# A change to a kernel

A Trainium2 kernel in raw Bass. Each change is traced through the code before it is run; then its result is given, and at the end why.

## The inputs

From the reference program:

~~~python
D_MODEL = 1024
BATCH = 1
SEQ = 256
DEPTH = 2
N_HEADS = 16
HEAD_DIM = D_MODEL // N_HEADS
NSA_KV_HEADS = 4
NSA_GROUP = N_HEADS // NSA_KV_HEADS
CMP_BLOCK = 32
CMP_STRIDE = 16
CMP_HIDDEN = 256
SEL_BLOCK = 64
SEL_TOPK = 16
WINDOW = 512
NSA_QBLOCK = 64
FOX_QBLOCK = 128
D_FF = int(round(8 * D_MODEL / 3 / 256)) * 256
N_BUCKETS = 32
MAX_DISTANCE = 128
N_A_LAYERS = DEPTH // 2
N_B_LAYERS = DEPTH - N_A_LAYERS
HD = N_HEADS * HEAD_DIM
KVD = NSA_KV_HEADS * HEAD_DIM
NSA_IN = HD + 6 * KVD + 3 * N_HEADS
EPS = 1e-6
NEG_INF = -1e30
SEL_FORCE = 1e4
kernel_name = 'yoco_nsa_fox_macaron_trunk'
_drawn_inputs = setup_inputs
def setup_inputs(seed: int = 0) -> dict:
    key = jax.random.key(seed)
    ks = jax.random.split(key, 17)
    nrm = jax.random.normal
    f32 = jnp.float32
    x = nrm(ks[0], (BATCH, SEQ, D_MODEL), f32)
    norm_g = 1.0 + 0.05 * nrm(ks[1], (DEPTH, 3, D_MODEL), f32)
    ffn_w_in = nrm(ks[2], (DEPTH, 2, D_MODEL, 2 * D_FF), f32) * D_MODEL ** -0.5
    ffn_w_out = nrm(ks[3], (DEPTH, 2, D_FF, D_MODEL), f32) * D_FF ** -0.5
    nsa_w_in = nrm(ks[4], (N_A_LAYERS, D_MODEL, NSA_IN), f32) * D_MODEL ** -0.5
    nsa_cmp_pos = 0.5 * nrm(ks[5], (N_A_LAYERS, 2, CMP_BLOCK, HEAD_DIM), f32)
    nsa_cmp_w1 = nrm(ks[6], (N_A_LAYERS, 2, CMP_BLOCK * HEAD_DIM, CMP_HIDDEN), f32) * (CMP_BLOCK * HEAD_DIM) ** -0.5
    nsa_cmp_w2 = nrm(ks[7], (N_A_LAYERS, 2, CMP_HIDDEN, HEAD_DIM), f32) * CMP_HIDDEN ** -0.5
    nsa_w_out = nrm(ks[8], (N_A_LAYERS, HD, D_MODEL), f32) * HD ** -0.5
    rel_bias = 0.5 * nrm(ks[9], (N_BUCKETS, N_HEADS), f32)
    kv_norm_g = 1.0 + 0.05 * nrm(ks[10], (D_MODEL,), f32)
    fox_w_kvf = jnp.concatenate([nrm(ks[11], (D_MODEL, 2 * HD), f32) * D_MODEL ** -0.5,
                                 0.1 * nrm(ks[12], (D_MODEL, N_HEADS), f32) * D_MODEL ** -0.5], axis=1)
    fox_b_f = 4.0 + 0.5 * nrm(ks[13], (N_HEADS,), f32)
    fox_w_q = nrm(ks[14], (N_B_LAYERS, D_MODEL, HD), f32) * D_MODEL ** -0.5
    fox_w_out = nrm(ks[15], (N_B_LAYERS, HD, D_MODEL), f32) * HD ** -0.5
    final_g = 1.0 + 0.05 * nrm(ks[16], (D_MODEL,), f32)
    return {'x': x, 'norm_g': norm_g, 'ffn_w_in': ffn_w_in, 'ffn_w_out': ffn_w_out,
            'nsa_w_in': nsa_w_in, 'nsa_cmp_pos': nsa_cmp_pos, 'nsa_cmp_w1': nsa_cmp_w1,
            'nsa_cmp_w2': nsa_cmp_w2, 'nsa_w_out': nsa_w_out, 'rel_bias': rel_bias,
            'kv_norm_g': kv_norm_g, 'fox_w_kvf': fox_w_kvf, 'fox_b_f': fox_b_f,
            'fox_w_q': fox_w_q, 'fox_w_out': fox_w_out, 'final_g': final_g}
def setup_inputs(seed=0):
    import zlib
    import numpy as np
    out = dict(_drawn_inputs(seed))
    spreads = {}
    factors = {'kv_norm_g': 4.158}
    for name, (base, spread) in spreads.items():
        noise = np.random.default_rng([zlib.crc32(name.encode()), seed]).standard_normal(out[name].shape)
        drawn = base * np.exp(spread * noise) if base else spread * noise
        out[name] = __import__('jax').numpy.asarray(drawn.astype(out[name].dtype))
    for name, factor in factors.items():
        out[name] = (out[name] * factor).astype(out[name].dtype)
    return out
~~~

## The kernel

This version passes the check below. Parts that the changes do not touch are left out, as marked.

~~~python
import math
from contextlib import ExitStack
import numpy as np
import concourse.bass as bass
from concourse import mybir
F32 = mybir.dt.float32
F32R = mybir.dt.float32r
BF16 = mybir.dt.bfloat16
ALU = mybir.AluOpType
ACT = mybir.ActivationFunctionType
AX = mybir.AxisListType
P = 128
SEQ, D = 256, 1024
NT = SEQ // P
KT = D // P
H, DH = 16, 64
G = 4
KVD = G * DH
DFF = 2816
FC = 256
NJ = DFF // FC
# ... lines 22 to 29 left out
SCALE = DH ** -0.5
# ... lines 31 to 35 left out
U_NSA = U_FFN0 + FFN_UNITS
U_CMP = [U_NSA + 6, U_NSA + 10]
U_NSAQ = [U_NSA + 8, U_NSA + 12]
U_NSA_OUT = U_NSA + 14
U_FFN1 = U_NSA_OUT + 4
U_KV = U_FFN1 + FFN_UNITS
U_FFN2 = U_KV + 8
U_FOXQ = U_FFN2 + FFN_UNITS
U_FOX_OUT = U_FOXQ + 4
U_FFN3 = U_FOX_OUT + 4
U_END = U_FFN3 + FFN_UNITS
U_FFN = [U_FFN0, U_FFN1, U_FFN2, U_FFN3]
# ... lines 48 to 54 left out
    before = ADD_BEFORE[name]
# ... lines 56 to 65 left out
def yoco_trunk(nc, x, norm_g, ffn_w_in, ffn_w_out, nsa_w_in, nsa_cmp_pos, nsa_cmp_w1, nsa_cmp_w2,
               nsa_w_out, rel_bias, kv_norm_g, fox_w_kvf, fox_b_f, fox_w_q, fox_w_out, final_g, out):
    ctx = ExitStack()
    with ctx:
# ... lines 70 to 86 left out
        qT = sb("qT", [P, H // 2, SEQ])
        nat = sb("nat", [P, 5120])
        kblk = sb("kblk", [P, 2, 8, SEQ])
        bias = sb("bias", [P, H, SEQ])
# ... lines 91 to 96 left out
        w2k = sb("w2k", [P, 2, 2, DH])
        w2v = sb("w2v", [P, 2, DH])
# ... lines 99 to 107 left out
        epst = sb("epst", [P, 1])
        half_sq = sb("half_sq", [P, 2 * NT])
        junk = sb("junk", [P, 3])
# ... lines 111 to 127 left out
        vd = nat[:, 4096:5120].rearrange("p (t a n) -> p t a n", t=NT, a=2)
        kf = nat[:, 0:2048].rearrange("p (t n) -> p t n", t=NT)
        vf = nat[:, 2048:4096].rearrange("p (t n) -> p t n", t=NT)
# ... lines 131 to 141 left out
        decay0 = low[:, :].rearrange("p (h n) -> p h n", h=H)
# ... lines 143 to 163 left out
        acc = [ps(f"acc{i}") for i in range(4)]
# ... lines 165 to 202 left out
        s_rt = sem("round_turned")
        s_ra = sem("round_copied_act")
        s_rd = sem("round_copied_dve")
# ... lines 206 to 220 left out
        s_sc = sem("cmp_scores")
# ... lines 222 to 226 left out
        s_co = sem("cmp_values")
        s_cog = sem("cmp_gated")
        s_qk = sem("scores")
# ... lines 230 to 247 left out
        s_decay = sem("decay_ready")
# ... lines 249 to 260 left out
        def _(sp):
# ... lines 262 to 299 left out
            for xk in range(2):
# ... lines 301 to 305 left out
                matrix(nsa_w_in[0], U_NSAQ[xk], [xk * CW])
            matrix(nsa_w_out[0], U_NSA_OUT, [0, CW])
# ... lines 308 to 311 left out
            matrix(fox_w_out[0], U_FOX_OUT, [0, CW])
# ... lines 313 to 320 left out
        def _(pe):
# ... lines 322 to 349 left out
            def unit(b, c, half, banks):
                u = b + 2 * c + half
                unit_in(u % RING, half, banks, u + 1)
# ... lines 353 to 408 left out
            def ffn(f, following=None):
                b, n0, h0 = U_FFN[f], NJ * f, (NJ + 1) * f
# ... lines 411 to 419 left out
                hidden_turn(2 * (n0 + 1))
                with pe.Fori(1, NJ - 1) as j:
# ... lines 422 to 430 left out
                    hidden_turn(2 * j + 2 * n0 + 2)
                    out_part(slot, 1, 1).then_inc(s_used, 1)
                u = b + 3 * (NJ - 1) - 1
                for t in range(NT):
                    for half in range(2):
                        pe.wait_ge(s_lo, u + half + 1)
                        mm = rows4((u + half) % RING, half, t, inb[t][:, :])
                        if t == NT - 1:
                            mm.then_inc(s_used, 1)
                            if half == 0:
                                pe.wait_ge(s_glo, h0 + NJ - 1)
                                hidden_turn(2 * (n0 + NJ) - 1, [0])
# ... lines 443 to 450 left out
                hidden_turn(2 * (n0 + NJ), [1])
# ... lines 452 to 463 left out
            def round_(r, parts):
                if r % 12 >= 2:
                    pe.wait_ge(s_ra, r - 1)
                    pe.wait_ge(s_rd, r - 1)
# ... lines 468 to 477 left out
            def scores(n, kidx, p):
                s1, s0 = acc[2 * (n % 2)], acc[2 * (n % 2) + 1]
                pe.matmul(s1[:, :], qT[:, p, P:2 * P], kblk[:, :, kidx, :], start=True,
                          stop=True).then_inc(s_qk, 1)
                pe.matmul(s0[:, 0:2 * P], qT[:, p, 0:P], kblk[:, :, kidx, 0:P], start=True,
                          stop=True).then_inc(s_qk, 1)
            def turn_probs(n, n_first):
                pe.wait_ge(s_exp, 4 * n + 4)
                if n > n_first:
                    pe.wait_ge(s_pta, n)
                    pe.wait_ge(s_ptd, n)
                for h in range(2):
                    parts = [h * P, 2 * P + h * SEQ, 2 * P + h * SEQ + P]
                    for i, c in enumerate(parts):
                        mm = pe.transpose(tb[h][:, i * P:(i + 1) * P], probs[:, n % 2, c:c + P],
                                          ident[:, :])
                    mm.then_inc(s_pt, 1)
            def values(n, n_first, v):
                pe.wait_ge(s_pta, n + 1)
                pe.wait_ge(s_ptd, n + 1)
                if n > n_first:
                    pe.wait_ge(s_on, n)
                for h in range(2):
                    o = inb[0]
                    mm = pe.matmul(o[:, h * DH:(h + 1) * DH], pT[:, n % 2, h, 0:P], v(0, h),
                                   start=True, stop=True)
                    for k in range(2):
                        mm = pe.matmul(o[:, P + h * DH:P + (h + 1) * DH],
                                       pT[:, n % 2, h, (1 + k) * P:(2 + k) * P], v(k, h),
# ... lines 507 to 520 stand in the diff
            def turn_o(g, first):
                if g:
                    pe.wait_ge(s_olo, first + g)
                if first:
                    pe.wait_ge(s_on, 16 + 2 * g + 2)
                else:
                    pe.wait_ge(s_oadd, 2 * g + 2)
                for i in range(2):
                    for t in range(NT):
                        p = 2 * g + i
                        mm = pe.transpose(inb[1][:, i * SEQ + t * P:i * SEQ + (t + 1) * P],
                                          xn[:, t, p * P:(p + 1) * P], ident[:, :])
                mm.then_inc(s_ot, 1)
            def project_first(b, first):
                pe.wait_ge(s_lo, b + 1)
                pe.wait_ge(s_olo, first + 2)
                rows4(b % RING, 0, 0, acc[0][:, :])
            def project_out(b, first, following):
                rows4(b % RING, 0, 1, acc[1][:, :]).then_inc(s_used, 1)
# ... lines 540 to 561 left out
            unit(U_NSA, 1, 0, acc[0:2])
# ... lines 563 to 565 left out
            unit(U_NSA, 1, 1, acc[0:2])
# ... lines 567 to 570 left out
            unit(U_NSA, 2, 0, inb)
# ... lines 572 to 579 left out
            unit(U_NSA, 2, 1, inb)
# ... lines 581 to 595 left out
                    mm = pe.transpose(inb[0][:, (2 * xk + c) * GN:(2 * xk + c + 1) * GN],
                                      hid[:, xk, c * P:(c + 1) * P], ident[0:GN, 0:GN])
                mm.then_inc(s_hidt, 1)
            pe.wait_ge(s_flo, 1)
            compress(0, 0)
            copied(3)
            kv_round(6, 3, 0)
            kv_round(7, 3, 2)
            compress(0, 1)
            pe.wait_ge(s_gate, 1)
            unit(U_NSAQ[0], 0, 0, acc[2:4])
            unit(U_NSAQ[0], 0, 1, acc[2:4])
            turn_hidden(0)
            pe.wait_ge(s_flo, 2)
            compress(1, 0)
            copied(4)
            pair_round(8, xn, 0)
            pair_round(9, xn, 1)
# ... lines 614 to 622 stand in the diff
                              start=c == 0, stop=c == 1)
                for e in range(2):
                    for c in range(2):
                        mm = pe.matmul(inb[1][0:HN, 64 + e * DH:64 + (e + 1) * DH],
                                       hidv_rows[:, c, e * HN:(e + 1) * HN], w2v[:, c, :],
                                       start=c == 0, stop=c == 1)
# ... lines 629 to 636 stand in the diff
                mm.then_inc(s_sc, 1)
            def cmp_turn():
                pe.wait_ge(s_cp, 1)
                for t in range(NT):
                    for e in range(2):
                        c0 = (t * H + 8 * e) * NCMP
                        mm = pe.transpose(inb[1][0:HN, (2 * t + e) * P:(2 * t + e + 1) * P],
                                          pc[:, c0:c0 + HN], ident[:, :])
                mm.then_inc(s_cpt, 1)
            def cmp_values(c):
                t, e = CMP_PIECES[c]
                if c == 0:
                    pe.wait_ge(s_cpc, 1)
                else:
# ... lines 651 to 669 stand in the diff
            ffn(1, "kv")
            first_chunk(U_KV, inb, "kv")
            pe.wait_ge(s_tailw, 4)
            pe.wait_ge(s_rstd_h, 1)
            for t in range(NT):
                pe.matmul(acc[3][0:H, t * P:(t + 1) * P], rstd_h[:, t, :], ident[:, :], start=True, stop=True)
            tail(H)
            unit(U_KV, 1, 0, acc[0:2])
            unit(U_KV, 1, 1, acc[0:2])
            copied(6)
            pair_round(12, kf, 0)
            pair_round(13, kf, 1)
            unit(U_KV, 2, 0, inb)
            copied(7)
            pair_round(14, kf, 2)
            pair_round(15, kf, 3)
            unit(U_KV, 2, 1, inb)
            pe.wait_ge(s_neg, 1)
            for t in range(NT):
                mm = pe.transpose(acc[2][:, t * H:(t + 1) * H], rfl[:, t * P:(t + 1) * P],
                                  ident[0:H, 0:H])
            mm.then_inc(s_ct, 1)
            def kv_banks_free():
                rounds_copied(16)
                pe.wait_ge(s_cq, 1)
            last_chunk(U_KV + 6, acc[0:2], "ffn2", kv_banks_free)
            ffn(2, "fox")
            first_chunk(U_FOXQ, acc[0:2], "fox")
            unit(U_FOXQ, 1, 0, inb)
# ... lines 699 to 713 stand in the diff
        @block.scalar
        def _(act):
            def hi(u):
                if u >= U_END:
                    return
                act.wait_ge(s_raw[u % RING], 32 * (u // RING + 1))
                if u >= RING:
                    act.wait_ge(s_used, u - RING + 1)
                act.copy(whi[u % RING][:, :], raw[u % RING][:, :]).then_inc(s_hi, 1)
            def hi_loop(u, j):
                act.wait_ge(s_raw[u % RING], 32 * (j - 1) + 32 * (u // RING + 1))
                act.wait_ge(s_used, 3 * (j - 1) + u - RING + 1)
                act.copy(whi[u % RING][:, :], raw[u % RING][:, :]).then_inc(s_hi, 1)
            def squares(name, t):
                if name == "ffn0":
                    act.wait_ge(s_x[t], 16)
                else:
                    act.wait_ge(s_xadd, max(added(name, t, 0), added(name, t, 1)))
                act.activation(xn[:, t, :], xs[:, t, :], ACT.Square,
                               accum_out=ss[:, t:t + 1]).then_inc(s_sumsq, 1)
            def rms(name):
                act.wait_ge(s_sumsq, NT * NORMS.index(name) + NT)
                act.activation(ss[:, NT:2 * NT], ss[:, 0:NT], ACT.Sqrt, bias=epst[:, :],
# ... lines 737 to 801 left out
                hidden_last_hi(h0 + NJ + 1, 1)
            def chunk_q(bank, c, used):
                act.wait_ge(s_used, used)
                act.mul(xn[:, 0, c * CW:(c + 1) * CW], bank[:, :], rstd_q[:, :]).then_inc(s_nat_a, 1)
            def lower(r, dst):
                act.wait_ge(s_rt, r + 1)
                act.copy(dst, tb[r % 2][0:DH, :]).then_inc(s_ra, 1)
            def q_half(r, i):
                act.wait_ge(s_rt, r + 1)
                act.copy(qT[:, 2 * i, :], tb[r % 2][:, 0:SEQ]).then_inc(s_ra, 1)
            def exps(n):
                act.wait_ge(s_nmax, n + 1)
                for i in range(4):
                    t, h = divmod(i, 2)
                    c0, w = (h * P, P) if t == 0 else (2 * P + h * SEQ, SEQ)
                    act.activation(probs[:, n % 2, c0:c0 + w], probs[:, n % 2, c0:c0 + w], ACT.Exp,
                                   bias=nmx[:, n % 4, i:i + 1],
                                   accum_out=lsum[:, n % 4, i:i + 1]).then_inc(s_exp, 1)
            def pt_copy(n):
# ... lines 821 to 828 stand in the diff
                    if i in between:
                        between[i]()
            for i, (dst, src) in enumerate([
                    (work[0:48, 0:P], norm_g.rearrange("l n (k p) -> (l n k) p", p=P)),
                    (work[48:56, 0:P], kv_norm_g.rearrange("(k p) -> k p", p=P)),
                    (work[0:32, P:2 * P], nsa_cmp_pos.rearrange("l x (t c) d -> (l x t) (c d)", c=2)),
                    (rel_s[:, :], rel_bias)]):
                act.dma_start(dst, src).then_inc(s_small[i], 16)
            act.wait_ge(s_const, 1)
            act.mul(junk[:, 2:3], epst[:, :], 1.0)
            act.wait_ge(s_setup, 1)
            turned_half("ffn0", 0, 0)
            act.wait_ge(s_raw[0], 32)
            act.copy(whi[0][:, 0:UNIT // 2], raw[0][:, 0:UNIT // 2]).then_inc(s_half0, 1)
            act.copy(whi[0][:, UNIT // 2:UNIT], raw[0][:, UNIT // 2:UNIT]).then_inc(s_hi, 1)
            turned_half("ffn0", 0, 1)
            hi(1)
            squares("ffn0", 0)
            squares("ffn0", 1)
# ... lines 848 to 857 left out
            act.mul(kd[:, 0, 0:2].rearrange("p k g u d -> p (k g) u d"),
                    inb[0][:, :].rearrange("p (g d) -> p g d", d=DH).unsqueeze(2)
                    .broadcast_to([P, 8, 2, DH]), rstd[:, 0:1]).then_inc(s_nat_a, 1)
            hi(U_NSA + 4)
            def kv_copy(bank, kind, a, used):
                act.wait_ge(s_used, used)
                act.mul(kd[:, 0, kind], bank[:, 0:KVD].rearrange("p (g d) -> p g d", d=DH).unsqueeze(2)
                        .broadcast_to([P, G, 2, DH]), rstd[:, 0:1])
                act.mul(vd[:, 0, a, :], bank[:, KVD:2 * KVD], rstd[:, 0:1]).then_inc(s_nat_a, 1)
            def even_tokens(r):
                act.wait_ge(s_rt, r + 1)
                act.copy(k2[0:DH, r // 2, 2 * (r % 2):2 * (r % 2) + 2, :],
                         tb[r % 2][0:DH, :].rearrange("p (g m s) -> p g m s", g=2, s=2)[:, :, :, 0]
                         ).then_inc(s_ra, 1)
# ... lines 872 to 907 left out
            for r in range(2):
                lower(4 + r, kblk[0:DH, 0, 2 * r:2 * r + 2, :])
            hi(U_NSA + 7)
            kv_copy(inb[0], 3, 1, U_NSA + 6)
            hi(U_NSA + 8)
            for r in range(2):
                lower(6 + r, kblk[0:DH, 0, 4 + 2 * r:6 + 2 * r, :])
            hi(U_NSA + 9)
            window_hi(1)
            hi(U_NSA + 10)
            cmp_silu(0)
            hi(U_NSA + 11)
            chunk_q(acc[2], 0, U_NSA + 10)
            cmp_hidden_copy(0)
            hi(U_NSA + 12)
            q_half(8, 0)
            q_half(9, 1)
            hi(U_NSA + 13)
# ... lines 926 to 934 stand in the diff
                act.wait_ge(s_csh, 1)
                act.activation(pc, pc, ACT.Exp).then_inc(s_cexp, 1)
            def cmp_copy():
                act.wait_ge(s_cpt, 1)
                act.copy(pcT.rearrange("p c n -> p (c n)"), inb[1][0:HN, :]).then_inc(s_cpc, 1)
            items(0, 16, {2: cmp_exp, 5: cmp_copy, 11: lambda: o_hi(0, 0), 13: lambda: o_hi(1, 0),
                          15: lambda: o_hi(2, 0)})
            o_hi(3, 0)
            act.wait_ge(s_hi, U_NSA_OUT + 3)
            hi(U_NSA_OUT + 3)
            hi(U_NSA_OUT + 4)
            boundary("ffn1", U_FFN1 + 1)
            ffn(1)
            boundary("kv", U_KV + 1)
            act.copy(gwhi[:, 0:KT * H], fl_w[:, :, :].rearrange("p k n -> p (k n)")).then_inc(s_tailw, 1)
            hi(U_KV + 3)
            act.wait_ge(s_used, U_KV + 2)
            act.mul(kf[:, 0, 0:CW], inb[0][:, :], rstd[:, 0:1]).then_inc(s_nat_a, 1)
            hi(U_KV + 4)
            act.wait_ge(s_fa, 1)
            act.activation(fexp, raux, ACT.Exp).then_inc(s_fexp, 1)
            act.wait_ge(s_fexp, 1)
            act.activation(flog, fexp, ACT.Ln, bias=1.0).then_inc(s_flog, 1)
# ... lines 958 to 960 left out
            for i in range(2):
                lower(12 + i, kblk[0:DH, 0, 2 * i:2 * i + 2, :])
            hi(U_KV + 6)
            for i in range(2, 4):
                lower(12 + i, kblk[0:DH, 0, 2 * i:2 * i + 2, :])
            hi(U_KV + 7)
            act.wait_ge(s_used, U_KV + 6)
            act.mul(vf[:, 0, 0:CW], inb[0][:, :], rstd[:, 0:1]).then_inc(s_nat_a, 1)
            hi(U_KV + 8)
            act.wait_ge(s_tile0, TILE0.index("kv") + 1)
            act.mul(vf[:, 0, CW:2 * CW], acc[0][:, :], rstd[:, 0:1]).then_inc(s_nat_a, 1)
            turned("ffn2", 0)
            hi(U_KV + 9)
            turned("ffn2", 1)
            hi(U_FFN2 + 2)
            ffn(2)
            boundary("fox", U_FOXQ + 1)
            hi(U_FOXQ + 3)
            chunk_q(acc[0], 0, U_FOXQ + 2)
# ... lines 980 to 988 stand in the diff
                          7: lambda: o_hi(2, 4)})
            o_hi(3, 4)
            act.wait_ge(s_hi, U_FOX_OUT + 3)
            hi(U_FOX_OUT + 3)
            hi(U_FOX_OUT + 4)
            boundary("ffn3", U_FFN3 + 1)
            ffn(3)
            for t in range(NT):
                act.wait_ge(s_xadd, added("final", t, 0))
                act.activation(squares_out[:, 0:CW], xs[:, t, 0:CW], ACT.Square,
                               accum_out=half_sq[:, t:t + 1]).then_inc(s_fin, 1)
                act.wait_ge(s_fin, 3 * t + 1)
                act.activation(half_sq[:, NT + t:NT + t + 1], half_sq[:, t:t + 1], ACT.Identity,
                               bias=epst[:, :], scale=1.0 / D).then_inc(s_fin, 1)
                act.wait_ge(s_xadd, added("final", t, 1))
                act.activation(squares_out[:, CW:2 * CW], xs[:, t, CW:2 * CW], ACT.Square,
                               accum_out=ss[:, t:t + 1]).then_inc(s_fin, 1)
                act.wait_ge(s_fin, 3 * t + 3)
                act.activation(ss[:, NT + t:NT + t + 1], ss[:, t:t + 1], ACT.Sqrt,
                               bias=half_sq[:, NT + t:NT + t + 1], scale=1.0 / D).then_inc(s_rms, 1)
# ... lines 1009 to 1011 left out
        def _(dve):
# ... lines 1013 to 1017 left out
            def lo(u):
                if u >= U_END:
                    return
                dve.wait_ge(s_hi, u + 1)
                dve.tensor_tensor(wlo[u % RING][:, :], raw[u % RING][:, :],
                                  whi[u % RING][:, :].bitcast(F32), ALU.subtract).then_inc(s_lo, 1)
# ... lines 1024 to 1050 left out
            def boundary(name, u, add):
                turned(name, 0)
                add(1)
                lo(u)
                turned(name, 1)
                lo(u + 1)
# ... lines 1057 to 1074 left out
            def ffn(f):
                b, n0, h0 = U_FFN[f], NJ * f, (NJ + 1) * f
                hidden(2 * n0)
                lo(b + 3)
                lo(b + 4)
                with dve.Fori(1, NJ - 1) as j:
                    hidden_lo(j + h0)
                    lo_loop(b + 5, j)
                    hidden(2 * j + 2 * n0)
# ... lines 1084 to 1086 left out
                last = 2 * n0 + 2 * (NJ - 1)
                hidden_tile(last, 0)
                hidden_last_lo(h0 + NJ, 0)
                lo(b + FFN_UNITS - 1)
                hidden_tile(last + 1, 1)
                lo(b + FFN_UNITS)
# ... lines 1093 to 1110 left out
            def chunk_q(bank, c, used):
                dve.wait_ge(s_used, used)
                dve.tensor_scalar(xn[:, 1, c * CW:(c + 1) * CW], bank[:, :], rstd[:, 1:2], SCALE,
                                  ALU.mult, ALU.mult).then_inc(s_nat_d, 1)
            def upper(r, dst):
                dve.wait_ge(s_rt, r + 1)
                dve.tensor_copy(dst, tb[r % 2][DH:P, :]).then_inc(s_rd, 1)
            def q_half(r, i):
                dve.wait_ge(s_rt, r + 1)
                dve.wait_ge(s_ra, r + 1)
                dve.tensor_copy(qT[:, 2 * i + 1, :], tb[r % 2][:, SEQ:2 * SEQ]).then_inc(s_rd, 1)
            def add_max(n, p, table0):
                for i in (2, 3, 0, 1):
                    t, h = divmod(i, 2)
                    if h == 0:
                        dve.wait_ge(s_qk, 2 * n + (1 if t else 2))
                    if t:
                        dst = probs[:, n % 2, 2 * P + h * SEQ:2 * P + (h + 1) * SEQ]
                        src = acc[2 * (n % 2)][:, h * SEQ:(h + 1) * SEQ]
                        tab = bias[:, 2 * p + h, :]
                    else:
                        dst = probs[:, n % 2, h * P:(h + 1) * P]
                        src = acc[2 * (n % 2) + 1][:, h * P:(h + 1) * P]
                        tab = table0(2 * p + h)
                    dve.tensor_tensor_reduce(dst, src, tab, 1.0, -3e38, ALU.add, ALU.max,
                                             mx[:, n % 4, i:i + 1]).then_inc(s_max, 1)
                dve.wait_ge(s_max, 4 * n + 4)
                dve.tensor_scalar(nmx[:, n % 4, :], mx[:, n % 4, :], -1.0, None, ALU.mult).then_inc(s_nmax, 1)
            def pt_copy(n):
                dve.wait_ge(s_pt, 2 * n + 2)
                dve.tensor_copy(pT[:, n % 2, 1, :], tb[1][:, 0:3 * P]).then_inc(s_ptd, 1)
            def output(n, p, branch, direct):
                if n:
                    dve.wait_ge(s_on, n)
                dve.wait_ge(s_pv, n + 1)
                step(dve.reciprocal(linv[:, :], lsum[:, n % 4, :]))
                o = inb[0][:, 0:2 * P].rearrange("p (t h d) -> p t h d", t=2, h=2)
                if branch is None:
                    w, dst = linv, onat[:, :, 2 * p:2 * p + 2, :]
                else:
                    g = gate[:, :, :].rearrange("p t (h c) -> p t h c", c=3)[:, :, 2 * p:2 * p + 2, branch]
                    step(dve.tensor_tensor(lw[:, :].rearrange("p (t h) -> p t h", t=2),
                                           linv[:, :].rearrange("p (t h) -> p t h", t=2), g, ALU.mult))
                    w, dst = lw, onat[:, :, 2 * p:2 * p + 2, :] if direct else otmp[:, n % 2]
                    if n >= 10:
                        dve.wait_ge(s_oadd, n - 9)
# ... lines 1157 to 1168 stand in the diff
            dve.wait_ge(s_setup_t, 1)
            dve.tensor_copy(gains[:, :], inb[1][:, 0:56]).then_inc(s_setup, 1)
            dve.wait_ge(s_setup, 1)
            turned_half("ffn0", 0, 0)
            dve.wait_ge(s_half0, 1)
            dve.tensor_tensor(wlo[0][:, 0:UNIT // 2], raw[0][:, 0:UNIT // 2],
                              whi[0][:, 0:UNIT // 2].bitcast(F32), ALU.subtract).then_inc(s_half1, 1)
            dve.wait_ge(s_hi, 1)
            dve.tensor_tensor(wlo[0][:, UNIT // 2:UNIT], raw[0][:, UNIT // 2:UNIT],
                              whi[0][:, UNIT // 2:UNIT].bitcast(F32), ALU.subtract).then_inc(s_lo, 1)
            turned_half("ffn0", 0, 1)
            dve.wait_ge(s_setup_t, 2)
            dve.tensor_copy(posT[:, :], acc[0][:, 64:96])
            dve.tensor_copy(tbT[:, :], acc[0][0:H, 96:128]).then_inc(s_setup, 1)
            lo(1)
            turned("ffn0", 1)
            lo(2)
            root("ffn0")
# ... lines 1187 to 1191 left out
            lo(U_NSA + 3)
            dve.wait_ge(s_used, U_NSA + 2)
            dve.tensor_scalar(kd[:, 1, 0:2].rearrange("p k g u d -> p (k g) u d"),
                              inb[1][:, :].rearrange("p (g d) -> p g d", d=DH).unsqueeze(2)
                              .broadcast_to([P, 8, 2, DH]), rstd[:, 1:2], None, ALU.mult).then_inc(s_nat_d, 1)
            lo(U_NSA + 4)
            def kv_copy(bank, kind, a, used):
                dve.wait_ge(s_used, used)
                dve.tensor_scalar(kd[:, 1, kind], bank[:, 0:KVD].rearrange("p (g d) -> p g d", d=DH)
                                  .unsqueeze(2).broadcast_to([P, G, 2, DH]), rstd[:, 1:2], None, ALU.mult)
                dve.tensor_scalar(vd[:, 1, a, :], bank[:, KVD:2 * KVD], rstd[:, 1:2], None, ALU.mult).then_inc(s_nat_d, 1)
            def odd_tokens(r):
                dve.wait_ge(s_rt, r + 1)
                dve.tensor_copy(k2[DH:P, r // 2, 2 * (r % 2):2 * (r % 2) + 2, :],
                                tb[r % 2][DH:P, :].rearrange("p (g m s) -> p g m s", g=2, s=2)[:, :, :, 1]
                                ).then_inc(s_rd, 1)
            def windows(xk):
                dve.wait_ge(s_ra, 2 * xk + 2)
                dve.wait_ge(s_rd, 2 * xk + 2)
# ... lines 1211 to 1224 left out
            lo(U_NSA + 5)
# ... lines 1226 to 1228 left out
            odd_tokens(3)
            lo(U_NSA + 6)
            window_lo(0)
            for r in range(2):
                upper(4 + r, kblk[DH:P, 1, 2 * r:2 * r + 2, :])
            windows(1)
            lo(U_NSA + 7)
            kv_copy(inb[1], 3, 1, U_NSA + 6)
            lo(U_NSA + 8)
            for r in range(2):
                upper(6 + r, kblk[DH:P, 1, 4 + 2 * r:6 + 2 * r, :])
            lo(U_NSA + 9)
            window_lo(1)
            lo(U_NSA + 10)
            lo(U_NSA + 11)
            chunk_q(acc[3], 0, U_NSA + 10)
            lo(U_NSA + 12)
            q_half(8, 0)
# ... lines 1247 to 1254 stand in the diff
                for u in range(2):
                    dve.tensor_copy(kcb[u * DH:(u + 1) * DH, :, u, :],
                                    inb[1][u * DH:(u + 1) * DH, 0:GN].rearrange("p (g n) -> p g n", g=G))
                for e in range(2):
                    v = inb[1][0:HN, 64 + e * DH:64 + (e + 1) * DH].unsqueeze(1).broadcast_to([HN, 8, DH])
                    ins = dve.tensor_tensor(vblk[:, e], v,
                                            blkmask[:, :].unsqueeze(2).broadcast_to([HN, 8, DH]), ALU.mult)
                ins.then_inc(s_kcb, 1)
            pcr = pc.rearrange("p (r n) -> p r n", n=NCMP)
            def cmp_shift():
                dve.wait_ge(s_sc, 1)
                step(dve.tensor_tensor(pc, inb[1][:, 0:NT * H * NCMP],
                                       biasc.rearrange("p t h n -> p (t h n)"), ALU.add))
                step(dve.tensor_reduce(cmx[:, :], pcr, AX.X, ALU.max))
                dve.tensor_tensor(pcr, pcr, cmx[:, :].unsqueeze(2).broadcast_to([P, NT * H, NCMP]),
                                  ALU.subtract).then_inc(s_csh, 1)
            def cmp_probs():
                dve.wait_ge(s_cexp, 1)
                step(dve.tensor_reduce(csum[:, :], pcr, AX.X, ALU.add))
                for t in range(NT):
                    ins = dve.tensor_tensor(pc4[:, t], pc4[:, t],
                                            cmask01[:, t, :].unsqueeze(1).broadcast_to([P, H, NCMP]), ALU.mult)
                ins.then_inc(s_cp, 1)
                step(dve.reciprocal(cw[:, :], csum[:, :]))
                dve.wait_ge(s_gate, 1)
                step(dve.tensor_tensor(cw[:, :].rearrange("p (t h) -> p t h", t=NT),
                                       cw[:, :].rearrange("p (t h) -> p t h", t=NT),
                                       gate[:, :, :].rearrange("p t (h c) -> p t h c", c=3)[:, :, :, 0],
                                       ALU.mult))
            def cmp_gated(c):
                t, e = CMP_PIECES[c]
                dve.wait_ge(s_co, c + 1)
                if c:
                    dve.wait_ge(s_cadd, c)
                w = cw[:, t * H + 8 * e:t * H + 8 * e + 8].unsqueeze(2).broadcast_to([P, 8, DH])
                dve.tensor_tensor(ctmp, inb[1][:, :].rearrange("p (h d) -> p h d", h=8), w,
# ... lines 1291 to 1299 stand in the diff
                   13: lambda: o_lo(1, 0), 15: lambda: o_lo(2, 0)})
            o_lo(3, 0)
            dve.wait_ge(s_lo, U_NSA_OUT + 3)
            lo(U_NSA_OUT + 3)
            for t in range(NT):
                mixer_add("nsa", U_NSA_OUT, 0, t)
            lo(U_NSA_OUT + 4)
            mixer_add("nsa", U_NSA_OUT, 1, 0)
            boundary("ffn1", U_FFN1 + 1, lambda t: mixer_add("nsa", U_NSA_OUT, 1, t))
            ffn(1)
            boundary("kv", U_KV + 1, lambda t: ffn_add(1, t))
            dve.wait_ge(s_tailw, 3)
            dve.tensor_tensor(gwlo[:, 0:KT * H], fl_w[:, :, :].rearrange("p k n -> p (k n)"),
                              gwhi[:, 0:KT * H].bitcast(F32), ALU.subtract).then_inc(s_tailw, 1)
            dve.tensor_copy(rstd_h[:, :, :], rstd[:, :].unsqueeze(2).broadcast_to([P, NT, H])).then_inc(s_rstd_h, 1)
            lo(U_KV + 3)
            dve.wait_ge(s_used, U_KV + 2)
            dve.tensor_scalar(kf[:, 1, 0:CW], inb[1][:, :], rstd[:, 1:2], None, ALU.mult).then_inc(s_nat_d, 1)
            dve.wait_ge(s_tail, 2)
# ... lines 1319 to 1323 left out
            lo(U_KV + 4)
            lo(U_KV + 5)
# ... lines 1326 to 1330 left out
            for i in range(2):
                upper(12 + i, kblk[DH:P, 1, 2 * i:2 * i + 2, :])
# ... lines 1333 to 1339 left out
            lo(U_KV + 6)
            step(dve.tensor_tensor_scan(rfl, fcor, flog, 0.0, ALU.mult, ALU.add))
            dve.tensor_scalar(raux, rfl, -1.0, None, ALU.mult).then_inc(s_neg, 1)
            for i in range(2, 4):
                upper(12 + i, kblk[DH:P, 1, 2 * i:2 * i + 2, :])
            lo(U_KV + 7)
            dve.wait_ge(s_used, U_KV + 6)
            dve.tensor_scalar(vf[:, 1, 0:CW], inb[1][:, :], rstd[:, 1:2], None, ALU.mult).then_inc(s_nat_d, 1)
            dve.wait_ge(s_ct, 1)
            dve.tensor_copy(cq[:, :, :].rearrange("p t h -> p (t h)"), acc[2][:, 0:NT * H]).then_inc(s_cq, 1)
            lo(U_KV + 8)
            turned("ffn2", 0)
            dve.wait_ge(s_used, U_KV + 8)
            dve.tensor_scalar(vf[:, 1, CW:2 * CW], acc[1][:, :], rstd[:, 1:2], None, ALU.mult).then_inc(s_nat_d, 1)
            lo(U_KV + 9)
            turned("ffn2", 1)
            lo(U_FFN2 + 2)
            ffn(2)
            boundary("fox", U_FOXQ + 1, lambda t: ffn_add(2, t))
            lo(U_FOXQ + 3)
            chunk_q(acc[1], 0, U_FOXQ + 2)
# ... lines 1361 to 1370 stand in the diff
                  {3: lambda: o_lo(0, 4), 5: lambda: o_lo(1, 4), 7: lambda: o_lo(2, 4)})
            o_lo(3, 4)
            dve.wait_ge(s_lo, U_FOX_OUT + 3)
            lo(U_FOX_OUT + 3)
            for t in range(NT):
                mixer_add("fox", U_FOX_OUT, 0, t)
            lo(U_FOX_OUT + 4)
            mixer_add("fox", U_FOX_OUT, 1, 0)
            boundary("ffn3", U_FFN3 + 1, lambda t: mixer_add("fox", U_FOX_OUT, 1, t))
            ffn(3)
            dve.wait_ge(s_fg, 16)
            for t in range(NT):
                if t:
                    ffn_add(3, t)
                dve.wait_ge(s_xadd, added("final", t, 1))
                step(dve.tensor_tensor(xn[:, t, :], xs[:, t, :], finalb, ALU.mult))
                dve.wait_ge(s_rms, NORMS.index("final") + t + 1)
                dve.reciprocal(rstd[:, t:t + 1], ss[:, NT + t:NT + t + 1]).then_inc(s_rfin, 1)
# ... lines 1389 to 1392 left out
        def _(pool):
# ... lines 1394 to 1398 left out
            pool.memset(epst[:, :], EPS)
# ... lines 1400 to 1437 left out
            for h in range(H):
                pool.dma_start(bias[:, h, :], bass.AP(tensor=scratch_b.tensor, offset=h * 512 + P - 1,
# ... lines 1440 to 1444 left out
            pool.tensor_copy(biasc[:, 1], bias[:, :, end:end + (NCMP - 1) * CMP_STRIDE + 1:CMP_STRIDE])
            pool.tensor_copy(biasc[:, 0, :, 0:7],
                             bias[:, :, P + end:P + end + 6 * CMP_STRIDE + 1:CMP_STRIDE]).then_inc(s_biasc, 1)
# ... lines 1448 to 1456 left out
            split(U_NSA_OUT + 2)
# ... lines 1458 to 1470 left out
            pool.dma_start(bias[:, :, :].rearrange("p h n -> p (h n)"),
# ... lines 1472 to 1476 left out
            for h in range(0, H, 4):
                d0, d1 = decay0[:, h:h + 4, :], bias[:, h:h + 4, :]
# ... lines 1479 to 1482 left out
                pool.tensor_tensor(d1[:, :, P:SEQ], d1[:, :, P:SEQ], cmask_h, ALU.add).then_inc(s_decay, 1)
            split(U_FOX_OUT + 2)
# ... lines 1485 to 1501 left out
~~~

## The check

Each version is built for the chip and then run in the instruction-level simulator with its race detector on. The run must end, and the outputs must be finite and agree with the reference within bounds. A version can fail by a data race, a semaphore race, a deadlock, NaN or inf, wrong values, a read of memory that it has not written, or a refusal by the build. The simulator fills memory that was never written with NaN and refuses most reads of bytes that still belong to an earlier tile. The race detector takes semaphore waits and drains, with what follows from them, as order. Queue order serves between TensorE's matmuls and transposes, except in the row-tile case below; on another engine it does not order a compute instruction's write after an earlier compute instruction's read, whatever the distance. It also counts as data races, when nothing orders them, two engines on one PSUM bank and 32-partition quadrant, reads included; two matmuls from different row tiles of one tiling mode into one bank and quadrant; and two Pool instructions in which different Q7 cores both read or both write the same 16 partitions, the cores being counted from each operand's start partition. A wait on an engine's compute instruction covers its earlier compute instructions. Most reads of SBUF or PSUM bytes last written under another tensor's name are refused, padding included.

## Change 1, to the kernel above

~~~diff
--- before.py
+++ after.py
@@ -507,14 +507,14 @@
                                        start=k == 0, stop=k == 1)
                 mm.then_inc(s_pv, 1)
             def items(n0, kidx, v, count, before, between):
-                for i in range(count + 1):
+                for i in range(1, count + 1):
                     if i + 1 < count:
                         scores(n0 + i + 1, kidx(i + 1), (i + 1) % 8)
                     if i in before:
                         before[i]()
                     if i < count:
                         turn_probs(n0 + i, n0)
-                    if i >= 1:
+                    if i >= 2:
                         values(n0 + i - 1, n0, v(i - 1))
                     if i in between:
                         between[i]()
@@ -614,9 +614,16 @@
             compress(1, 1)
             unit(U_NSAQ[1], 0, 0, acc[2:4])
             turn_hidden(1)
-            unit(U_NSAQ[1], 0, 1, acc[2:4])
-            pe.wait_ge(s_ra, 10)
-            pe.wait_ge(s_rd, 10)
+            def rounds_copied(n):
+                pe.wait_ge(s_ra, n)
+                pe.wait_ge(s_rd, n)
+            def nsa_keys(i):
+                return i // 2
+            def nsa_values(i):
+                g = i % 8 // 2
+                return lambda k, h: vd[:, k, i // 8, g * DH:(g + 1) * DH]
+            def fox_values(i):
+                return lambda k, h: vf[:, k, (2 * i + h) * DH:(2 * i + h + 1) * DH]
             def cmp_layer2():
                 for c in range(2):
                     pe.matmul(inb[1][:, 0:GN], w2k[:, c].rearrange("p u d -> p (u d)"), hidk[:, c, :],
@@ -629,8 +636,10 @@
                 mm.then_inc(s_cmp2, 1)
             def cmp_scores():
                 pe.wait_ge(s_kcb, 1)
-                for t in range(NT):
-                    for p in range(H // 2):
+                for p in range(H // 2):
+                    if p == H // 4:
+                        rounds_copied(12)
+                    for t in range(NT):
                         c0 = t * H * NCMP + 2 * p * NCMP
                         mm = pe.matmul(inb[1][:, c0:c0 + 2 * NCMP], qT[:, p, t * P:(t + 1) * P],
                                        kcb[:, p // 2].rearrange("p u n -> p (u n)"), start=True, stop=True)
@@ -651,19 +660,21 @@
                     pe.wait_ge(s_cog, c)
                 pe.matmul(inb[1][:, :], pcT[:, 2 * t + e, :], vblk[:, e].rearrange("p h d -> p (h d)"),
                           start=True, stop=True).then_inc(s_co, 1)
-            scores(0, 0, 0)
+            rounds_copied(10)
+            scores(0, nsa_keys(0), 0)
+            unit(U_NSAQ[1], 0, 1, acc[2:4])
+            turn_probs(0, 0)
             pe.wait_ge(s_hidc, 2)
             cmp_layer2()
             copied(5)
+            scores(1, nsa_keys(1), 1)
+            values(0, 0, nsa_values(0))
             pair_round(10, xn, 2)
             pair_round(11, xn, 3)
-            def rounds_copied(n):
-                pe.wait_ge(s_ra, n)
-                pe.wait_ge(s_rd, n)
-            items(0, lambda i: i // 2, lambda i: (lambda k, h: vd[:, k, i // 8, (i % 8 // 2) * DH:
-                                                              (i % 8 // 2 + 1) * DH]), 16,
-                  {0: lambda: rounds_copied(12), 15: lambda: project_first(U_NSA_OUT, 0)},
-                  {1: cmp_scores, 4: cmp_turn, 6: lambda: cmp_values(0), 7: lambda: cmp_values(1),
+            cmp_scores()
+            items(0, nsa_keys, nsa_values, 16,
+                  {15: lambda: project_first(U_NSA_OUT, 0)},
+                  {4: cmp_turn, 6: lambda: cmp_values(0), 7: lambda: cmp_values(1),
                    8: lambda: cmp_values(2), 9: lambda: cmp_values(3), 11: lambda: turn_o(0, 0),
                    13: lambda: turn_o(1, 0), 15: lambda: turn_o(2, 0)})
             project_out(U_NSA_OUT, 0, "ffn1")
@@ -699,15 +710,18 @@
             copied(10)
             pair_round(16, xn, 0)
             pair_round(17, xn, 1)
+            rounds_copied(17)
+            scores(16, 0, 0)
+            scores(17, 1, 1)
             unit(U_FOXQ, 1, 1, inb)
-            pe.wait_ge(s_ra, 17)
-            pe.wait_ge(s_rd, 17)
-            scores(16, 0, 0)
+            rounds_copied(18)
+            turn_probs(16, 16)
             copied(11)
+            values(16, 16, fox_values(0))
             pair_round(18, xn, 2)
             pair_round(19, xn, 3)
-            items(16, lambda i: i, lambda i: (lambda k, h: vf[:, k, (2 * i + h) * DH:(2 * i + h + 1) * DH]), 8,
-                  {0: lambda: rounds_copied(20), 7: lambda: project_first(U_FOX_OUT, 4)},
+            items(16, lambda i: i, fox_values, 8,
+                  {1: lambda: rounds_copied(20), 7: lambda: project_first(U_FOX_OUT, 4)},
                   {3: lambda: turn_o(0, 4), 5: lambda: turn_o(1, 4), 7: lambda: turn_o(2, 4)})
             project_out(U_FOX_OUT, 4, "ffn3")
             ffn(3)
@@ -821,8 +835,7 @@
                 act.wait_ge(s_pt, 2 * n + 1)
                 act.copy(pT[:, n % 2, 0, :], tb[0][:, 0:3 * P]).then_inc(s_pta, 1)
             def items(n0, count, between):
-                exps(n0)
-                for i in range(count):
+                for i in range(1, count):
                     pt_copy(n0 + i)
                     if i + 1 < count:
                         exps(n0 + i + 1)
@@ -926,9 +939,12 @@
             cmp_silu(1)
             hi(U_NSA + 14)
             cmp_hidden_copy(1)
+            act.activation(junk[:, 0:1], epst[:, :], ACT.Exp)
             hi(U_NSA + 15)
-            act.activation(junk[:, 0:1], epst[:, :], ACT.Exp)
+            exps(0)
             chunk_q(acc[2], 1, U_NSA + 14)
+            pt_copy(0)
+            exps(1)
             q_half(10, 2)
             q_half(11, 3)
             def cmp_exp():
@@ -980,9 +996,12 @@
             hi(U_FOXQ + 4)
             q_half(16, 0)
             q_half(17, 1)
+            act.activation(junk[:, 1:2], epst[:, :], ACT.Exp)
+            exps(16)
+            exps(17)
             hi(U_FOXQ + 5)
-            act.activation(junk[:, 1:2], epst[:, :], ACT.Exp)
             chunk_q(inb[0], 1, U_FOXQ + 4)
+            pt_copy(16)
             q_half(18, 2)
             q_half(19, 3)
             items(16, 8, {3: lambda: o_hi(0, 4), 5: lambda: o_hi(1, 4),
@@ -1157,12 +1176,12 @@
                 dve.tensor_tensor(dst, o, w[:, :].rearrange("p (t h) -> p t h", t=2).unsqueeze(3)
                                   .broadcast_to([P, 2, 2, DH]), ALU.mult).then_inc(s_on, 1)
             def items(n0, count, pair, table0, branch, between):
-                for i in range(count + 1):
+                for i in range(1, count + 1):
                     if i + 1 < count:
                         add_max(n0 + i + 1, pair(i + 1), table0)
                     if i < count:
                         pt_copy(n0 + i)
-                    if i >= 1:
+                    if i >= 2:
                         output(n0 + i - 1, pair(i - 1), branch(i - 1), i <= 8)
                     if i in between:
                         between[i]()
@@ -1247,8 +1266,6 @@
             q_half(9, 1)
             lo(U_NSA + 13)
             lo(U_NSA + 14)
-            lo(U_NSA + 15)
-            chunk_q(acc[3], 1, U_NSA + 14)
             def cmp_keys_values():
                 dve.wait_ge(s_biasc, 1)
                 dve.wait_ge(s_cmp2, 1)
@@ -1291,9 +1308,14 @@
                                   ALU.mult).then_inc(s_cog, 1)
             dve.wait_ge(s_bias, 16 * H)
             add_max(0, 0, lambda h: bias[:, h, P:2 * P])
+            lo(U_NSA + 15)
+            chunk_q(acc[3], 1, U_NSA + 14)
+            pt_copy(0)
+            add_max(1, 1, lambda h: bias[:, h, P:2 * P])
+            cmp_keys_values()
+            output(0, 0, 1, True)
             q_half(10, 2)
             q_half(11, 3)
-            cmp_keys_values()
             items(0, 16, lambda i: i % 8, lambda h: bias[:, h, P:2 * P], lambda i: 1 + i // 8,
                   {1: cmp_shift, 3: cmp_probs, 6: lambda: cmp_gated(0), 7: lambda: cmp_gated(1),
                    8: lambda: cmp_gated(2), 9: lambda: cmp_gated(3), 11: lambda: o_lo(0, 0),
@@ -1361,10 +1383,13 @@
             lo(U_FOXQ + 4)
             q_half(16, 0)
             q_half(17, 1)
+            dve.wait_ge(s_decay, H // 4)
+            add_max(16, 0, lambda h: decay0[:, h, :])
+            add_max(17, 1, lambda h: decay0[:, h, :])
             lo(U_FOXQ + 5)
             chunk_q(inb[1], 1, U_FOXQ + 4)
-            dve.wait_ge(s_decay, H // 4)
-            add_max(16, 0, lambda h: decay0[:, h, :])
+            pt_copy(16)
+            output(16, 0, None, True)
             q_half(18, 2)
             q_half(19, 3)
             items(16, 8, lambda i: i, lambda h: decay0[:, h, :], lambda i: None,
~~~

### Trace

1. Hunks in order.
- PE `items`: trips start at 1, values from trip 2.
- PE NSA: `rounds_copied(10)`, `scores(0)` precede `unit(U_NSAQ[1],0,1,acc[2:4])`. `turn_probs(0)`, `scores(1)`, `values(0)` precede rounds 10 and 11. `cmp_scores` is p-major, moved before `items`, with `rounds_copied(12)` inside.
- PE FOX: `scores(16)`, `scores(17)` after `rounds_copied(17)`; `turn_probs(16)`, `values(16)` before rounds 18 and 19; `rounds_copied(20)` at trip 1.
- ACT `items`: trips from 1; `exps(0)`, `pt_copy(0)`, `exps(1)` and `exps(16)`, `exps(17)`, `pt_copy(16)` pulled out.
- DVE likewise: `add_max`, `pt_copy`, `output` for items 0/16, `add_max` for 1/17; `lo(U_NSA+15)` and `chunk_q` now follow `add_max(0)`; `cmp_keys_values` precedes rounds 10 and 11.

2. Is each item done exactly once? PE NSA: scores 0 and 1 outside, trip 1 gives 2, trip 14 gives 15. Turns: 0 outside, trips 1 to 15. Values: 0 outside, trip 2 gives 1, trip 16 gives 15. DVE maxima and outputs have the same split. ACT: `exps` 0 and 1 outside, trip 1 gives 2; `pt_copy` 0 outside, then 1 to 15. FOX with count 8 gives 16 to 23 on all three engines. The peeled outputs use branch 1 and None with direct True, which equals `i <= 8` at i = 1. Totals match.

3. Does the NSA prologue deadlock? `hi_loop` adds 32 to one slot's count and 3 to `s_used` per trip, so RING is 3. ACT `hi(U_NSA+15)` needs `s_used` U_NSA+13, the increment of unit U_NSA+12, already issued by PE. DVE `add_max(0)` needs `s_qk` 1 and 2 from `scores(0)`, which needs rounds 0 to 9 copied; both `q_half(9,1)` calls come earlier in their streams. Unit U_NSA+13 needs `lo(U_NSA+13)`, still ahead of `add_max(0)`. ACT `exps(0)` needs `s_nmax` 1. PE `turn_probs(0)` then gets `s_exp` 4. DVE's delayed `lo(U_NSA+15)` needs `hi(U_NSA+15)`, which ACT issues before `exps(0)`. No cycle here.

4. Next: `copied(5)` needs both second `chunk_q` calls, which need `s_used` U_NSA+14 from unit 13, issued before `turn_probs(0)`. `scores(1)` then raises `s_qk` to 4. DVE `add_max(1)` gives `s_nmax` 2, ACT `exps(1)` runs, and ACT reaches `q_half(10,2)`. `values(0)` needs `s_pta` 1 and `s_ptd` 1, both issued before `add_max(1)`/`exps(1)`. DVE `output(0)` needs `s_pv` 1, available. `cmp_keys_values` needs `s_cmp2`, issued before `scores(1)`. `cmp_scores` at p = 4 needs 12 rounds; both engines get there without needing `s_sc`. The order is consistent.

5. Banks: may `scores(1)` overwrite acc[2], acc[3] too early? They hold the second q chunk, read by `chunk_q(acc[2],1)` and `chunk_q(acc[3],1)`. `copied(5)`, whose body is left out but which already guards `pair_round(10, xn, 2)` reading both halves, stands ahead. `scores(0)` takes acc[0], acc[1]; if `compress` used them, `turn_hidden(1)` reads `hid` after the silu. Its wait is in left-out lines, but the unit moved behind `scores(0)` waits only on `s_lo`, so no visible ACT order is lost.

6. tb banks: `turn_probs(0)` writes tb[0], tb[1], last holding rounds 8 and 9; `rounds_copied(10)` precedes. `pair_round(10)` waits only `s_ra`/`s_rd` 9, which does not cover `pt_copy(0)`. Does something else? `values(0)` ahead of it waits `s_pta` 1 and `s_ptd` 1, which covers both. `turn_probs(1)` overwrites rounds 10 and 11: `rounds_copied(12)` in `cmp_scores` comes first. For FOX, `rounds_copied(18)` precedes `turn_probs(16)`, `values(16)` waits 17 on both before round 18, and trip 1's `before` gives `rounds_copied(20)` before `turn_probs(17)`.

7. inb banks: `values(0)` writes inb[0], last read by the hidden copy; `pe.wait_ge(s_hidc, 2)` is earlier. `values(1)` waits `s_on` 1, set by `output(0)`. `cmp_scores` overwrites inb[1] after `s_kcb` 1, whose increment follows the DVE reads. FOX `values(16)` overwrites the chunk in inb[0] after `copied(11)`.

8. Score operands: q rounds 8 and 9 give qT[:,0..3]; `scores(1)` and trip 1's `scores(2)` read 1 and 2. `cmp_scores` reads 0..3 before the wait and 4..7 after it. FOX: round 16 copies qT[:,0] on ACT and qT[:,1] on DVE; `rounds_copied(17)` covers both for scores 16 and 17. `scores(18)` reads qT[:,2] from round 17, covered by `rounds_copied(18)`.

9. Does `output(0)` damage q rows awaiting rounds 10 and 11? `turn_o` reads the output from `xn`, so `onat` is the same memory. `output(0)` writes columns 0:128. Rounds 10 and 11 read the second half, 512:1024, since `chunk_q` c = 1 fills it. Columns 0:512 were read by rounds 8 and 9, and DVE's `q_half(9,1)` waited `s_rt` 10. The same holds for `output(16)`.

10. probs, pT and score-bank reuse: `add_max(2)` overwrites probs slot 0 after DVE `pt_copy(0)` saw `s_pt` 2. `add_max(18)` follows `pt_copy(16)`; `add_max(17)` uses slot 1, last turned for item 15, already copied. `scores(2)` and `scores(18)` reuse acc[0:2] after turns 0 and 16 waited for the exps. `pt_copy(2)` overwrites pT slot 0 after turn 2, which PE issues after `values(0)`; matmuls complete in program order by the Trainium skill's TensorE page. A middle trip, i = 8, keeps the old order.

11. Does pT slot 0, now written before `cmp_layer2` ends, share bytes with `hidk`, `hidv_rows` or w2? Those declarations are left out except w2k/w2v, which are own tensors. The point stays open, with no printed sign of overlap. `probs` slot 0 was already written alongside `cmp_layer2`.

12. Gate for `output(0)`: PE waits `s_gate` before unit U_NSAQ[0], and DVE's `chunk_q` waits on the following `s_used`, so the read is ordered. `lsum` reaches DVE through `s_exp`, PE, `s_pv`.

13. FOX deadlock: `hi(U_FOXQ+5)` after `exps(17)` needs `s_used` U_FOXQ+3. PE's next unit U_FOXQ+3 needs only the earlier `lo(U_FOXQ+3)`. Scores 16 and 17 precede it, so `exps(17)` is fed. `s_decay` waits on Pool, whose decay work precedes `split(U_FOX_OUT+2)`. Scores 17 write acc[2:4], idle since DVE's `turned("fox", 1)`, which precedes this norm on DVE.

14. `s_lo` has a Pool increment through `split(U_NSA_OUT+2)`, and `lo(U_NSA+15)` is later now. The body of `split` is left out; nothing printed shows it passing the DVE increment.

15. No fault is found. The riskiest new access is `pair_round(10)` overwriting tb[0] behind `pt_copy(0)`, closed by `pe.wait_ge(s_pta, n + 1)` and its `s_ptd` twin in `values(0)`. What remains is hidden aliasing and `split`. The forecast is a pass.

Verdict before the run: it passes the check (chance of passing: 83 in 100).

### Result

The version passed the check.

## Why change 1 passed

A near version failed with a data race:

~~~text
RaceCondition: Single-core race (core 0)
READ(qT) without proper synchronization with prior op WRITE(qT) which is Activation instruction #166, but this READ is only synchronized with Activation instructions through #161.
Prior Instruction I-3624 : ACT TensorCopy wait:S[round_turned]>=11 out=[dt.float32@qT_set+1024:[[2048, 128], [1, 256]]] in=[dt.float32@tb0_set:[[512, 128], [1, 256]]]  update:S[round_copied_act]++1
Current Instruction I-1287 :  PE Matmult out=[dt.float32@inb1_set+120:[[512, 128], [1, 30]]] in=[dt.float32@kcb_set+60:[[120, 128], [1, 30]], dt.float32@qT_set+1024:[[2048, 128], [1, 128]]] start_tensor_calc=True stop_tensor_calc=True tile_size=(128, 128) tile_position=(0, 0) 
~~~

From that version to this one:

~~~diff
--- before.py
+++ after.py
@@ -637,6 +637,8 @@
             def cmp_scores():
                 pe.wait_ge(s_kcb, 1)
-                for t in range(NT):
-                    for p in range(H // 2):
+                for p in range(H // 2):
+                    if p == H // 4:
+                        rounds_copied(12)
+                    for t in range(NT):
                         c0 = t * H * NCMP + 2 * p * NCMP
                         mm = pe.matmul(inb[1][:, c0:c0 + 2 * NCMP], qT[:, p, t * P:(t + 1) * P],
@@ -672,5 +674,5 @@
             cmp_scores()
             items(0, nsa_keys, nsa_values, 16,
-                  {1: lambda: rounds_copied(12), 15: lambda: project_first(U_NSA_OUT, 0)},
+                  {15: lambda: project_first(U_NSA_OUT, 0)},
                   {4: cmp_turn, 6: lambda: cmp_values(0), 7: lambda: cmp_values(1),
                    8: lambda: cmp_values(2), 9: lambda: cmp_values(3), 11: lambda: turn_o(0, 0),
~~~

The code decides it: every qT row must be copied before a matmul reads it. Change 1 moves `cmp_scores()` ahead of `items`, directly behind `pair_round(11, xn, 3)`, where copies of rounds 10 and 11 may still be running. The original kernel waited in trip 0 (`0: lambda: rounds_copied(12)`) and computed these scores in trip 1.

Here the p-major loop reads qT rows 0 to 3, filled by rounds 8 and 9 and covered by `rounds_copied(10)`. At `p == H // 4`, p = 4, it runs `rounds_copied(12)` before reading rows 4 to 7.

The near version kept that wait in trip 1, after `cmp_scores()`. Its message names the pair: I-3624, waiting for `round_turned` 11, is ACT's `q_half(10, 2)` writing `qT_set+1024`, 4 × 256, row 4. I-1287 reads that row into `inb1_set+120`, 2 × 4 × 15, so p = 4, t = 0. PE was synchronized with ACT only through #161, while the write is #166.

The tb banks also hold: `pair_round(10)` itself waits for 9 copies, but `values(0)` before it waits for `s_pta` 1 and `s_ptd` 1.

On a chip. No chip run of this version is shown, and a pass in the simulator leaves that open.

The trace in hindsight. The forecast was right. Step 8 decided it: rows 0 to 3 are read before the wait and 4 to 7 after it. Step 6 closed the tb reuse, and steps 3, 4 and 13 the new waiting chains. Step 15 ranked `pair_round(10)` behind `pt_copy(0)` as riskiest, while the near run broke at the qT read. Steps 5, 7, 11, 12 and 14 leaned partly on left-out bodies: `copied`, `compress`, the hidden copies, the gate's producer, the buffer declarations and `split`. The pass settles for the checker the doubts of steps 11 and 14 about hidden aliasing and `split`.

To carry over. When a matmul loop moves ahead of the loop whose hook held its semaphore wait, list which operand rows each copy round fills, and check that the wait stands before the first read of a late row.
